# A change to a kernel

A Trainium2 kernel in raw Bass. Each change is traced through the code before it is run; then its result is given, and at the end why.

## The inputs

From the reference program:

~~~python
D_MODEL = 1024
BATCH = 1
SEQ = 128
DEPTH = 2
DEC_BATCH = 1
DEC_SEQ = 256
PAST_LEN = 128
GRID_W = 64
N_HEADS = 8
QK_NOPE = 64
QK_ROPE = 32
QK_DIM = QK_NOPE + QK_ROPE
V_DIM = 64
Q_LORA = 384
KV_LORA = 256
ROPE_THETA = 10000.0
Q_BLOCK = 128
LRU_WIDTH = 1024
LRU_BLOCKS = 8
LRU_BW = LRU_WIDTH // LRU_BLOCKS
CONV_W = 4
LRU_C = 8.0
FF_HIDDEN = -(-8 * D_MODEL // (3 * 256)) * 256
N_MOD = 6
EPS = 1e-6
OFF_KV = Q_LORA
OFF_KR = OFF_KV + KV_LORA
OFF_LX = OFF_KR + QK_ROPE
OFF_LG = OFF_LX + LRU_WIDTH
OFF_MG = OFF_LG + LRU_WIDTH
IN_COLS = OFF_MG + 2 * D_MODEL
kernel_name = "hybrid_mla_rglru_diffusion_step"
~~~

The reference program's inputs, by name, type and shape:

~~~text
x_prompt: float32 [1, 128, 1024]
x_sample: float32 [1, 256, 1024]
cache_ckv: float32 [1, 2, 128, 256]
cache_krope: float32 [1, 2, 128, 32]
state_lru_fwd: float32 [1, 2, 1024]
state_lru_bwd: float32 [1, 2, 1024]
c: float32 [1, 1024]
c_ctx: float32 [1024]
w_mod: float32 [2, 1024, 6144]
b_mod: float32 [2, 6144]
g_pre_mix: float32 [2, 1024]
g_post_mix: float32 [2, 1024]
g_pre_ffn: float32 [2, 1024]
g_post_ffn: float32 [2, 1024]
w_in: float32 [2, 1024, 4768]
g_q: float32 [2, 384]
w_q_up: float32 [2, 384, 768]
g_kv: float32 [2, 256]
w_kv_up: float32 [2, 256, 1024]
w_o_mla: float32 [2, 512, 1024]
conv_w: float32 [2, 4, 1024]
conv_b: float32 [2, 1024]
w_rg: float32 [2, 2, 8, 128, 128]
b_rg: float32 [2, 2, 1024]
w_ig: float32 [2, 2, 8, 128, 128]
b_ig: float32 [2, 2, 1024]
lru_lambda: float32 [2, 2, 1024]
w_o_lru: float32 [2, 1024, 1024]
w_out: float32 [2, 1024, 1024]
w_ffn_in: float32 [2, 1024, 5632]
w_ffn_out: float32 [2, 2816, 1024]
~~~

## The kernel

This version passes the check below. Parts that the changes do not touch are left out, as marked.

~~~python
from contextlib import ExitStack
import numpy as np
import concourse.bass as bass
from concourse import mybir
P = 128
D = 1024
DEPTH = 2
PAST = 128
HEADS = 8
NOPE, ROPE, VD = 64, 32, 64
QK = NOPE + ROPE
QL, KVL = 384, 256
LRU = 1024
FF = 2816
NMOD = 6
GRID_W = 64
EPS = 1e-6
TP, TS = 128, 256
T = TP + TS
TK = T + PAST
C = D // P
FC = FF // P
# ... lines 23 to 30 left out
F = mybir.dt.float32
FR = mybir.dt.float32r
ALU = mybir.AluOpType
ACT = mybir.ActivationFunctionType
AX = mybir.AxisListType
EXP_LN = "natural_log_exp_and_others"
GROUPS = ((0, slice(0, TP)), (1, slice(TP, T)))
# ... lines 38 to 47 left out
NA = sum(k for _, k in ROWS_A.values())
NB = sum(k for _, k in ROWS_B.values())
MODS = ((6, "qk", "st_qkv"), (7, "gg1", "small"), (8, "m2a", "outs"), (9, "m1a", "outs"), (4, "m1b", None), (5, "ol1", None))
SUMMED = (10, 0, 2)
LATE = (6, 8)
EARLY = 4
# ... lines 54 to 58 left out
TILES = (1, 2, 0)
FIRST_LOADS = ((0, 2, 0, 512), (0, 4, 512, 256), (2, 2, 0, 512), (4, 2, 0, 512), (4, 4, 512, 256), (6, 2, 0, 512),
# ... lines 61 to 66 left out
        self.job, self.kc, self.cols, self.split, self.parts = job, kc, cols, split, parts
def plan_loads():
    loads = []
    def mod(r, quarters):
# ... lines 71 to 73 left out
        if (job, i) in SUM_AT:
            r, k = SUM_AT[job, i]
            loads.append(Load(("sum", r), 1, 1024, False, [("rows", "w_mod", k, 1, r * 512, 1024, 0)]))
    def w(job, name, c0, cols=512, chunks=(2, 2, 2, 2), second=None, gates_after=None):
        k0 = 0
# ... lines 79 to 148 left out
        self.sem, self.known = sem, known
# ... lines 150 to 152 left out
    def step(self, *label, by=1, layer=None):
        self.count += by
        if label:
            self.also(*label, layer=layer)
        return self.sem, by
# ... lines 158 to 163 left out
def program(nc, A, plan):
    new_plan = {}
    with ExitStack() as ctx:
        def sb(name, shape, dt=F):
            return ctx.enter_context(nc.sbuf_tensor(name, shape, dt))
        def sem(name):
            return ctx.enter_context(nc.semaphore(name))
# ... lines 171 to 179 left out
        act_at = -(-nc.sbuf_base // 32) * 32
        sb("act", [P, 2 * C * T])
        hh = nc.alloc_sbuf_tensor_at("act_high", [P, C, T], FR, offset=act_at)
# ... lines 183 to 188 left out
        ident = sb("ident", [P, P])
# ... lines 190 to 199 left out
        par = sb("par", [P, NA + NB])
        mod = sb("mod", [P, NMOD * C, 2])
        scale1 = sb("scale1", [P, C, 2])
        scale2 = sb("scale2", [P, C, 2])
        ss = sb("sums", [P, 24])
# ... lines 205 to 207 left out
        def total(r, g):
            if r == 6:
                return late_sums[:, g, :]
            if r == EARLY:
                return early_sums[:, g, :]
            if (r, g) == (2, 1):
                return partials[:, :]
            flat, at = (qkv_flat, 0) if r >= 8 else (y_flat, 1024 * r)
            return flat[:, at + 1024 * g:at + 1024 * g + 1024]
# ... lines 217 to 223 stand in the diff
        epsc = sb("epsc", [P, 2])
        sq_all = sb("sq", [P, 4, T])
        sq = [sq_all[:, i, :] for i in range(4)]
        squares_out = [sq_all[:, :, :].rearrange("p c t -> p (c t)")[:, 512 * i:512 * i + 512] for i in range(3)]
        t = [sb(f"t{i}", [P, T]) for i in range(2)]
        rstd = sb("rstd", [P, T])
        latent_sq = [*(q[:, :] for q in sq), rstd[:, :]]
        negmax = sb("negmax", [P, 2])
        psums = sb("psums", [P, 2])
        prec = sb("prec", [P, 2])
        def region(name, at, shape, dt=F):
            return nc.alloc_sbuf_tensor_at(name, shape, dt, offset=arena_at + at)
        TB = T * 4
        hidh = region("hid_high", 0, [P, FC, T], FR)
        hidl = region("hid_low", FC * TB, [P, FC, T], FR)
# ... lines 239 to 270 left out
        gain_ffn = nc.alloc_sbuf_tensor_at("gain_ffn", [P, 2, D], F, offset=act_at + C * T * 4)
        ROWS = {which: [nc.alloc_sbuf_tensor_at(f"{name}_{which}", [P, 2, P], F, offset=at + 1024 * i)
                        for i, name in enumerate(("gain_bias", "gain_post", "gain_row"))]
# ... lines 274 to 280 stand in the diff
        late_sums = nc.alloc_sbuf_tensor_at("late_mod_sums", [P, 2, D], F, offset=act_at + 4096)
        gain_rows_out = nc.dram_tensor("gain_rows_out", [2 * DEPTH, 2, D], F, kind="Internal").ap()
        def qt(h):
# ... lines 284 to 288 left out
        ps = [ctx.enter_context(nc.psum_tensor(f"bank{i}", [P, 512], F)) for i in range(8)]
        tensor_done = steps("tensor_done")
        scalar_done = steps("scalar_done")
        vector_done = steps("vector_done")
# ... lines 293 to 296 left out
        cache_full = steps("cache_full")
        stored = steps("stored")
        gpsimd_done = steps("gpsimd_done")
# ... lines 300 to 306 stand in the diff
        start_pe = sem("start_pe")
        start_ac = sem("start_ac")
        start_gp = sem("start_gp")
        end_store = sem("end_store")
        def in_layer(l):
            def at(s, *label, prev=False):
                return s.sem, s.value(l - 1 if prev else l, *label)
            return at
        def last(l, s):
            return s.sem, s.count
# ... lines 317 to 352 left out
        def bank(job, b):
            return ps[4 * set_of[job] + b]
# ... lines 355 to 363 left out
        def runs(l, kind, r):
            if kind == "mod":
                return l == 0
            return r in GAINS["ffn"] or l + 1 < DEPTH
# ... lines 368 to 372 left out
            return [(r, k < 0) for r in jobs[k][1]]
        def first_rows(kind, q):
            return partials[:, 512 * (q % 2) + 256 * kind:512 * (q % 2) + 256 * kind + 256]
# ... lines 376 to 382 stand in the diff
        @block.sync
        def _(sp):
# ... lines 385 to 391 stand in the diff
                c0 = D * kind + 256 * q
                sp.dma_start(first_mod[:, 2 * q + kind, :, :], A["w_mod"][0:1, :, c0:c0 + 256].rearrange("a (k p) n -> p (a k) n", p=P)
                             ).then_inc(start_mod[kind][q], 16)
            def constants_in():
                for buf, name in ((rot, "rot"), (rep, "rep"), (reprot, "reprot"), (cos, "cos"), (sin, "sin")):
                    sp.dma_start(buf[:, :], A[name]).then_inc(start_const, 16)
            for l in range(DEPTH):
# ... lines 399 to 401 left out
                def vector_rows(l):
                    if l > 0:
                        sp.wait_ge(*in_layer(l - 1)(PE, "par"))
                        sp.sem_inc(sync_passed, 1)
                    for dst, rows in ((rows_a, ROWS_A), (rows_b, ROWS_B)):
                        for name, (r0, k) in rows.items():
# ... lines 408 to 414 left out
                            sp.dma_start(dst[r0:r0 + k, :], src).then_inc(*rows_full.step(by=16))
                    rows_full.also("all", layer=l)
                def gain_inputs(which):
# ... lines 418 to 420 left out
                    bias = A["b_mod"][l:l + 1, 512 * r0:512 * r0 + D]
                    post = A["g_post_mix" if which == "mix" else "g_post_ffn"][l:l + 1, :]
# ... lines 423 to 428 left out
                def early_inputs():
                    sp.wait_ge(*at(VE, "y", "mix", 0, 1))
                    sp.sem_inc(sync_passed, 1)
                    bias = A["b_mod"][l + 1:l + 2, 512 * EARLY:512 * EARLY + D]
# ... lines 433 to 438 left out
                def early_rows():
# ... lines 440 to 442 left out
                    dst = gain_rows_out[s:s + 1, :, :].rearrange("s g (h b n) -> (s g) h b n", h=2, b=4)
# ... lines 444 to 447 left out
                def gain_rows(which):
# ... lines 449 to 451 left out
                    dst = gain_rows_out[s:s + 1, :, :].rearrange("s g (h b n) -> (s g) h b n", h=2, b=4)
# ... lines 453 to 492 left out
                for n, load in enumerate(LOADS):
# ... lines 494 to 534 left out
                    if l == 0 and n < len(FIRST_LOADS):
                        k0, kc, c0, cols = FIRST_LOADS[n]
                        parts = [("rows", "w_in", k0, kc, OFF_LX + c0, cols, 0)]
                    for part in parts:
                        if part[0] == "rows":
                            _, name, k0, kc, c0, cols, o = part
                            width = load.kc * load.cols // kc
                            dst = slot[:, 0:load.kc * load.cols].rearrange("p (k n) -> p k n", n=width)
# ... lines 543 to 545 left out
                        else:
                            _, name, d, n0, o = part
                            dst = slot[:, o:o + 256].rearrange("p (n e) -> p n e", e=P)
# ... lines 549 to 551 left out
            for a in TILES:
                for h in range(2):
                    half = slice(512 * h, 512 * h + 512)
                    sp.wait_ge(*in_layer(DEPTH - 1)(VE, "x", "ffn", a, h))
                    if a == 0:
                        dst = A["y_prompt"].rearrange("b t d -> (b t) d")[:, half]
                    else:
                        dst = A["y_sample"][0:1, P * (a - 1):P * a, half].rearrange("b p d -> (b p) d")
# ... lines 560 to 595 left out
        def _(pe):
# ... lines 597 to 610 left out
            for l in range(DEPTH):
# ... lines 612 to 614 left out
                def banks_free(job):
                    for (s, *label), prev in reads_before(job):
                        pe.wait_ge(*at(s, *label, prev=prev))
# ... lines 618 to 673 left out
                def mod_fold(r):
# ... lines 675 to 680 left out
                def row_sums(o, pairs):
                    last = 4 * len(pairs) - 1
                    for n, r in enumerate(pairs):
                        pe.wait_ge(*at(VE, "summed", r))
                        for i in range(2):
                            for g in range(2):
                                m = 4 * n + 2 * i + g
                                for b in range(4):
                                    ins = nc.tensor.matmul(o[32 * b:32 * b + 32, :], one_row[:, 31 - m:63 - m],
                                                           total(r, g)[:, 512 * i + P * b:512 * i + P * b + P], start=m == 0, stop=m == last,
                                                           skip_group_check=True)
                    return ins
                def early_sums_out():
                    pe.wait_ge(*at(VE, "summed", EARLY))
                    for i in range(2):
                        for g in range(2):
                            for b in range(4):
                                ins = nc.tensor.matmul(bank("fi5", i)[32 * b:32 * b + 32, T:512], one_row[:, 31 - g:63 - g],
                                                       total(EARLY, g)[:, 512 * i + P * b:512 * i + P * b + P], start=False, stop=g == 1,
                                                       skip_group_check=True)
                    ins.then_inc(*PE.step("early_sums"))
                def next_sums():
                    row_sums(bank("fo_b", 3)[:, 0:P], SUMMED[1:]).then_inc(*PE.step("next_sums"))
                def next_turned():
# ... lines 705 to 714 stand in the diff
                        pe.wait_ge(*at(VE, "partial", 5))
                        pe.wait_ge(*at(VE, "mix", 7))
                        for i, r in enumerate(GAINS[which]):
                            for b in range(4):
                                ins = nc.tensor.matmul(o[32 * b:32 * b + 32, P * i:P * i + P], rep[:, 0:32],
                                                       partial[PARTIAL[r]][:, P * b:P * b + P], start=True, stop=True,
                                                       skip_group_check=True)
                    else:
                        pe.wait_ge(*at(VE, "summed", 10))
                        for i, r in enumerate(GAINS[which]):
                            for g in range(2):
                                for b in range(4):
                                    ins = nc.tensor.matmul(o[32 * b:32 * b + 32, P * i:P * i + P], one_row[:, 31 - g:63 - g],
# ... lines 728 to 734 stand in the diff
                    def products(a, h, i):
                        n = loads[2 * i + h]
                        s = SIDX[n] % SPL
                        view = [w[:, :].rearrange("p (k n) -> p k n", n=512) for w in (wh[s], wl[s])]
                        toks = slice(P * a, P * a + P)
                        o = token_bank(job, a, h)[:, :]
                        for kk in range(2):
                            k = 2 * i + kk
                            nc.tensor.matmul(o, high[:, k, toks], view[0][:, kk, :], start=k == 0, stop=False)
                            nc.tensor.matmul(o, high[:, k, toks], view[1][:, kk, :], start=False, stop=False)
                            ins = nc.tensor.matmul(o, low[:, k, toks], view[0][:, kk, :], start=False, stop=k == 2 * pairs - 1)
                        return ins
                    for i in range(pairs - 2):
                        pe.wait_ge(*at(VE, "low", loads[2 * i]))
                        pe.wait_ge(*at(VE, ready, 2 * i + 1))
                        if i == 0:
                            for h in range(2):
                                pe.wait_ge(*at(VE, "low", loads[h]))
# ... lines 753 to 757 left out
                        else:
                            for h in range(2):
                                pe.wait_ge(*at(VE, "low", loads[2 * i + h]))
                                for a in TILES:
                                    ins = products(a, h, i)
                                ins.then_inc(*PE.step("used", loads[2 * i + h]))
                        if i in after:
                            after[i]()
                    for a in TILES:
                        for h in range(2):
                            for i in (pairs - 2, pairs - 1):
                                pe.wait_ge(*at(VE, ready, 2 * i + 1))
# ... lines 770 to 777 stand in the diff
                def turn_first(lp, pre, job):
                    atp = in_layer(lp)
                    for c in (0, 1):
                        turned(atp, pre, job, c, (1,), "turn_first", layer=lp)
                    for c in (0, 1):
                        turned(atp, pre, job, c, (2,), "turn_sample", layer=lp)
                    pe.wait_ge(*at(VE, "y", {"ffn": "mix", "mix": "ffn"}[pre], 0, 1))
                    for a in (1, 2):
# ... lines 786 to 793 stand in the diff
                        turned(atp, pre, job, c, (0,), "turned", layer=lp)
                    turn_next(lp, pre, job, 4)
                def turn_next(lp, pre, job, c):
                    atp = in_layer(lp)
                    pe.wait_ge(*atp(VE, "hfull", pre, c - (4 if c < 6 else 2)))
                    turned(atp, pre, job, c, TILES, "turned", layer=lp)
# ... lines 800 to 804 left out
                def first_product(kinds, q):
                    if q == 1:
                        pe.wait_ge(*at(AC, "moved", 6))
                    elif q > 1:
                        pe.wait_ge(*at(VE, "first", 1, q - 1))
                    for kind in kinds:
                        pe.wait_ge(start_mod[kind][q], 16)
                        o = first_sums(kind, q)
                        for k in range(C):
                            quad = slice(32 * (k % 4), 32 * (k % 4) + 32)
                            ins = nc.tensor.matmul(o[quad, :], cs[:, k, :], first_mod[:, 2 * q + kind, k, :], start=k < 4, stop=k >= 4,
# ... lines 816 to 832 stand in the diff
                    hooks = {16: lambda: first_product((0, 1), q + 1), 24: lambda: first_fold((0, 1), q + 1)} if q < 3 else {}
                    def product(o, weights, acts, c, last=False):
                        if count[0] in hooks:
                            hooks[count[0]]()
                        count[0] += 1
                        return nc.tensor.matmul(o[:, 0:T], weights, acts, start=last is None and c == 0, stop=bool(last))
                    for n, job, banks, base in ((FIRST_WIDE[q], "lx0", range(4), 0), (FIRST_PAIR[q // 2], "lx1", range(2), 0)):
                        s = n % SPL
                        k0, kc, _, cols = FIRST_LOADS[n]
                        high, low = ([w[:, 0:kc * cols].rearrange("p (k n) -> p k n", n=cols)] for w in (wh[s], wl[s]))
                        pe.wait_ge(*at(AC, "high", n))
                        for c in (2 * q, 2 * q + 1):
                            pe.wait_ge(*at(AC, "hh", "mix", c))
                            for g in banks:
                                product(bank(job, g), high[0][:, c - k0, P * g:P * g + P], hh[:, c, :], c, None)
                            pe.wait_ge(*at(VE, "low", n))
# ... lines 849 to 858 left out
                def first_rest():
                    for half, n in enumerate(FIRST_REST):
                        s = n % SPL
                        high, low = (w[:, :].rearrange("p (k n) -> p k n", n=256) for w in (wh[s], wl[s]))
# ... lines 863 to 879 left out
                if l == 0:
                    for a in range(3):
# ... lines 882 to 885 left out
                        for c in range(4):
                            turned(at, "mix", "fo", c, (a,), "turned" if a == 2 else f"turned{a}", layer=0)
                    pe.wait_ge(*at(rows_full, "all"))
                    nc.tensor.transpose(ps[0][:, 0:NA], rows_a[0:NA, :], ident[0:NA, 0:NA])
                    nc.tensor.transpose(ps[0][:, NA:NA + NB], rows_b[0:NB, :], ident[0:NB, 0:NB]).then_inc(*PE.step("par"))
                    first_fold((0,), 0)
                    def late_turned(c):
                        pe.wait_ge(*at(AC, "moved", (c - 4, c - 2)[c > 5]))
                        turned(at, "mix", "fo", c, range(3), "turned", layer=0)
                    late_turned(4)
# ... lines 896 to 903 stand in the diff
                    first_rest()
                else:
                    split_job("lx0", hh, hl, ready=(VE, "h", "mix"), ready_high=(AC, "hh", "mix"), between=turn_between(l, "mix", "fo", {3: (5,), 11: (6,), 15: (7,)}))
                    split_job("lx1", hh, hl)
                def gate_block(c):
# ... lines 909 to 911 left out
                    pe.wait_ge(*at(VE, "low", n))
                    banks_free(f"gate{c}")
# ... lines 914 to 933 left out
                def latent_norms():
                    banks_free("st_qkv")
                    pe.wait_ge(*at(VE, "latent_sum", "q"))
                    nc.tensor.matmul(bank("st_qkv", 0)[:, 0:T], ones[:, :], latent_sq[0], start=True, stop=True).then_inc(*PE.step())
                    pe.wait_ge(*at(VE, "latent_sum", "kv"))
# ... lines 939 to 944 stand in the diff
                    pe.wait_ge(start_const, 16 * 5)
                    mod_fold(7)
                    for k in range(KC):
                        nc.tensor.transpose(bank("small", 0)[:, k * P:k * P + P], cache_c[:, k * P:k * P + P], ident[:, :])
                    nc.tensor.transpose(bank("small", 1)[:, 0:P], cache_k[:, :, :].rearrange("p q r -> p (q r)"), ident[:, :]
# ... lines 950 to 1129 left out
                token_job("wo", hh, hl, "mix_low", {0: lambda: gain_sums("mix", "wo")} if l == 0 else {}, lambda: pe.wait_ge(*at(VE, "mix", 5)))
                turn_first(l, "ffn", "wo")
                for j in range(FC // 2):
                    split_job(f"fi{j}", hh, hl, ready=(VE, "h", "ffn") if j == 0 else None, ready_high=(AC, "hh", "ffn"),
                              between=turn_between(l, "ffn", "wo", {3: (5,), 11: (6,), 15: (7,)}) if j == 0 else None,
                              after={1: early_sums_out} if j == 5 and l + 1 < DEPTH else None)
                def output_sums():
# ... lines 1137 to 1144 stand in the diff
        def _(ac):
            ac.wait_ge(start_pe, 2)
            ac.wait_ge(start_gp, 7)
            nc.scalar.activation(cs[:, :, 0:2], ps[7][:, 0:2 * C].rearrange("p (g c) -> p c g", g=2), ACT.Silu
                                 ).then_inc(start_ac, 1)
            ac.sem_inc(AC.sem, 1)
            made = [0]
            used = [0, []]
            for l in range(DEPTH):
# ... lines 1154 to 1156 left out
                def highs(job, i, ahead=0, layer=l):
                    upto = layer * len(SPLIT) + SIDX[of_job(job)[i]] + ahead
                    while made[0] <= upto:
# ... lines 1160 to 1163 left out
                        ac.wait_ge(*atm(PE, "used", SPLIT[m - SPL], prev=m < SPL))
                        for high, w in pieces(LOADS[n], wh[m % SPL], raw[m % RAW]):
                            nc.scalar.activation(high, w, ACT.Copy).then_inc(*AC.step())
# ... lines 1167 to 1232 left out
                def inverse_root(which, src, n, dst=rstd):
# ... lines 1234 to 1236 left out
                    nc.scalar.activation(dst[:, :], dst[:, :], ACT.Exp, scale=-0.5).then_inc(*AC.step("rstd", which))
                def make_high(dst, src, label, *out):
                    ac.wait_ge(*label)
                    nc.scalar.activation(dst, src, ACT.Copy).then_inc(*AC.step(*out))
                def decay_power():
                    ac.wait_ge(*at(VE, "abslam"))
                    nc.scalar.activation(lam[0][:, :], lam[1][:, :], ACT.Exp, scale=-1.0).then_inc(*AC.step("explam"))
# ... lines 1244 to 1246 left out
                if l == 0:
# ... lines 1248 to 1253 left out
                    def move(chunks):
                        for c in chunks:
                            ac.wait_ge(*at(PE, "turned", "mix", c))
                            nc.scalar.activation(moved(c), turn_bank("fo", c)[:, 0:T], ACT.Copy).then_inc(*AC.step("moved", c))
# ... lines 1258 to 1263 stand in the diff
                        if q == 1:
# ... lines 1265 to 1273 stand in the diff
                else:
                    decay_power()
                    highs("lx1", 0)
                    decay_logarithm()
                highs("lx1", 3)
                def conv_centre(b):
                    for c in range(4 * b, 4 * b + 4):
                        ac.wait_ge(*at(PE, f"lx{b}", c % 4))
                        nc.scalar.activation(xc[:, c, :], bank(f"lx{b}", c % 4)[:, 0:T], ACT.Identity,
                                             scale=par_col("conv_w", 2 * C + c), bias=par_col("conv_b", c)
# ... lines 1284 to 1295 left out
                def lru_gates(b, after):
                    for j in range(4):
# ... lines 1298 to 1300 left out
                        for q in range(4):
                            ac.wait_ge(*at(PE, "gate", c, q))
                            dst = (r_ if q < 2 else i_)[:, q % 2, j, :]
                            nc.scalar.activation(dst, bank(f"gate{c}", q)[:, 0:T], ACT.Sigmoid,
                                                 bias=par_col("b_rg" if q < 2 else "b_ig", C * (q % 2) + c)
# ... lines 1306 to 1308 left out
                        for d in range(2):
                            nc.scalar.activation(tau[:, d, j, :], r_[:, d, j, :], ACT.Tanh,
                                                 scale=half_decay[:, C * d + c:C * d + c + 1]).then_inc(*AC.step())
# ... lines 1312 to 1481 left out
        def _(ve):
# ... lines 1483 to 1485 left out
            for l in range(DEPTH):
# ... lines 1487 to 1489 left out
                def own():
                    ve.wait_ge(*last(l, VE))
# ... lines 1492 to 1541 left out
                def mod_result(r):
# ... lines 1543 to 1545 left out
                    ve.wait_ge(*at(PE, "fold", r))
# ... lines 1547 to 1550 left out
                    rows = mod[:, 4 * r:4 * r + 4, :]
                    for g, o in enumerate(fold_tiles(r)):
                        nc.vector.tensor_reduce(rows[:, g, :], o.rearrange("p (q m) -> p m q", q=4)[:, 0:2, :], AX.X, ALU.add
                                                ).then_inc(*VE.step())
                    own()
                    bias = par[:, 4 * r:4 * r + 4].rearrange("p (g a) -> p g a", a=1).to_broadcast([P, 4, 2])
                    nc.vector.tensor_tensor(rows, rows, bias, ALU.add).then_inc(*VE.step("mod", r))
                def next_rows_out():
# ... lines 1559 to 1566 stand in the diff
                    nc.vector.tensor_tensor(mod[:, 4 * r:4 * r + 16, :].rearrange("p (r b) g -> p r b g", b=4), rows, bias, ALU.add
                                            ).then_inc(*VE.step())
                def next_mods():
                    ve.wait_ge(*at(PE, "next_turned"))
# ... lines 1571 to 1577 stand in the diff
                    ve.wait_ge(*at(PE, "gain_sums", which))
                    sums = bank(f"{job}_b", 2)[:, 0:2 * P].rearrange("p (h n) -> p h n", h=2)
                    nc.vector.tensor_tensor(row[:, :, :], sums, bias[:, :, :], ALU.add).then_inc(*VE.step())
                    own()
                    nc.vector.tensor_tensor(row[:, :, :], row[:, :, :], post[:, :, :], ALU.mult).then_inc(*VE.step("gain_rows", which))
                def early_rows():
                    bias, post, row = EARLY_ROWS
                    ve.wait_ge(*at(gain_full, "early_inputs"))
                    for i in range(2):
                        ve.wait_ge(*at(PE, "fi5", i))
                        nc.vector.tensor_tensor(row[:, i, :], bank("fi5", i)[:, T:512], bias[:, i, :], ALU.add).then_inc(*VE.step())
                    own()
                    nc.vector.tensor_tensor(row[:, :, :], row[:, :, :], post[:, :, :], ALU.mult).then_inc(*VE.step("early_rows"))
                def vec2(name):
                    return par_cols(name).rearrange("p (g a) -> p g a", a=1).to_broadcast([P, C, 2])
                def gain(dst, m, name, label, chunks=slice(0, C)):
                    own()
                    nc.vector.scalar_tensor_tensor(out=dst[:, chunks, :], in0=mod[:, m * C + chunks.start:m * C + chunks.stop, :], scalar=1.0,
                                                   in1=vec2(name)[:, chunks, :], op0=ALU.add, op1=ALU.mult).then_inc(*VE.step(*label))
                def shifted(pre, lp, job, dst_scale, shift, c, g):
                    toks = GROUPS[g][1]
                    src = moved(c) if (pre, lp) == ("mix", 0) else turn_bank(job, c)
                    nc.vector.tensor_scalar(t[c % 2][:, toks], src[:, toks], dst_scale[:, c, g:g + 1],
                                            mod[:, shift * C + c, g:g + 1], ALU.mult, ALU.add).then_inc(*VE.step())
                def normalise(pre, lp, job, next_job, dst_scale, shift, after, chunks=range(C), early=()):
                    atp = in_layer(lp)
                    def low(c):
# ... lines 1605 to 1634 left out
                def residual(job, post, pre, lp):
                    gains = GAIN[post]
                    def y(a, h):
                        half = slice(512 * h, 512 * h + 512)
                        ve.wait_ge(*at(AC, "ysq", post, a, h))
                        nc.vector.tensor_tensor(ytok[:, a, half], token_bank(job, a, h)[:, :], gains[:, min(a, 1), half], ALU.mult
                                                ).then_inc(*VE.step("y", post, a, h))
                    def add(a, h):
                        half = slice(512 * h, 512 * h + 512)
                        ve.wait_ge(*at(AC, "y_root", post, a))
                        ve.wait_ge(*at(VE, "y", post, a, h))
                        nc.vector.scalar_tensor_tensor(out=x[:, a, half], in0=ytok[:, a, half], scalar=ss[:, 18 + a:19 + a], in1=x[:, a, half],
                                                       op0=ALU.mult, op1=ALU.add).then_inc(*VE.step("x", post, a, h))
                    own()
                    ve.wait_ge(*at(gain_full, "spread", post))
                    for a in TILES:
                        if a == 0 and pre is not None:
                            scaled(pre, lp, 1)
                        y(a, 0)
# ... lines 1654 to 1661 stand in the diff
                        ve.wait_ge(*in_layer(lp)(AC, "first_half", pre))
                        nc.vector.tensor_scalar(ss[:, 15:16], ss[:, 6:7], 1.0 / D, EPS, ALU.mult, ALU.add
                                                ).then_inc(*VE.step("first_half", pre, layer=lp))
                def first_copy(kind, q):
                    ve.wait_ge(*at(PE, "first", kind, q))
                    nc.vector.tensor_copy(first_rows(kind, q), first_sums(kind, q)).then_inc(*VE.step("first", kind, q))
                def first_copies(q):
                    ve.wait_ge(*at(PE, "first", 1, q))
                    nc.vector.tensor_copy(partials[:, 512 * (q % 2):512 * (q % 2) + 512], ps[6][:, :]).then_inc(*VE.step("first", 0, q))
# ... lines 1671 to 1681 stand in the diff
                        shifted("mix", 0, "fo", scale1, 0, c, g)
# ... lines 1683 to 1688 stand in the diff
                    nc.vector.tensor_scalar(lam[3][:, :], par_cols("lru_lambda"), -1.0, None, ALU.mult).then_inc(*VE.step())
                    own()
                    nc.vector.tensor_tensor(lam[1][:, :], lam[3][:, :], par_cols("lru_lambda"), ALU.max).then_inc(*VE.step("abslam"))
                def decay_sum():
                    ve.wait_ge(*at(AC, "explam"))
                    nc.vector.tensor_scalar(lam[2][:, :], lam[0][:, :], 1.0, None, ALU.add).then_inc(*VE.step("onelam"))
                def decay_result():
                    ve.wait_ge(*at(AC, "lnlam"))
                    own()
                    nc.vector.tensor_scalar(lam[2][:, :], lam[2][:, :], -1.0, TINY, ALU.add, ALU.add).then_inc(*VE.step())
                    nc.vector.tensor_scalar(lam[1][:, :], lam[1][:, :], TINY, None, ALU.add).then_inc(*VE.step())
# ... lines 1700 to 1705 left out
                    nc.vector.scalar_tensor_tensor(out=lam[3][:, :], in0=lam[3][:, :], scalar=0.0, in1=lam[0][:, :],
                                                   op0=ALU.max, op1=ALU.add).then_inc(*VE.step())
# ... lines 1708 to 1740 left out
                def xc_low(c):
                    ve.wait_ge(*at(AC, "xc_high", c))
                    nc.vector.tensor_tensor(xcl[:, c % 2, :], xc[:, c, :], xch[:, c % 2, :].bitcast(F), ALU.subtract
                                            ).then_inc(*VE.step("xc_low", c))
# ... lines 1745 to 1750 stand in the diff
                        for g, toks in GROUPS:
                            a, b = toks.start, toks.stop
                            dst = slice(a - min(off, 0), b - max(off, 0))
                            frm = slice(dst.start + off, dst.stop + off)
                            ve.wait_ge(VE.sem, VE.count - (1 if i else 0))
                            nc.vector.scalar_tensor_tensor(out=xc[:, c, dst], in0=lruh[:, c, frm], scalar=par_col("conv_w", tap * C + c),
                                                           in1=xc[:, c, dst], op0=ALU.mult, op1=ALU.add).then_inc(*VE.step())
                    VE.also("conv", c)
                def scans(c, j):
# ... lines 1760 to 1763 left out
                    for g, toks in GROUPS:
                        init = 0.0 if g == 0 else par_col("state_lru_fwd", c)
                        nc.vector.tensor_tensor_scan(tau[:, 0, j, toks], r_[:, 0, j, toks], i_[:, 0, j, toks], init,
                                                     ALU.mult, ALU.add).then_inc(*VE.step())
                    for g, toks in GROUPS:
                        init = 0.0 if g == 0 else par_col("state_lru_bwd", c)
                        nc.vector.tensor_tensor_scan(tau[:, 1, j, toks][:, ::-1], r_[:, 1, j, toks][:, ::-1],
                                                     i_[:, 1, j, toks][:, ::-1], init, ALU.mult, ALU.add).then_inc(*VE.step())
# ... lines 1772 to 1828 left out
                nc.vector.tensor_tensor(latent_sq[0], latent_sq[0], latent_sq[1], ALU.add).then_inc(*VE.step())
                nc.vector.tensor_tensor(latent_sq[QC], latent_sq[QC], latent_sq[QC + 1], ALU.add).then_inc(*VE.step("latent_sum", "kv"))
                own()
                nc.vector.tensor_tensor(latent_sq[0], latent_sq[0], latent_sq[2], ALU.add).then_inc(*VE.step("latent_sum", "q"))
# ... lines 1833 to 1839 left out
                gated(7)
                lows("m2a", 2)
                mod_partial(7)
# ... lines 1843 to 1848 stand in the diff
                input_scales(6)
                lows("m2b", 1)
                scans(5, 1)
                input_scales(7)
# ... lines 1853 to 1988 left out
                    nc.vector.tensor_tensor(ybuf[:, c, :], ybuf[:, c, :], t[c % 2][:, :], ALU.add).then_inc(*VE.step("mix", c))
# ... lines 1990 to 2003 left out
                def hid_low(c):
# ... lines 2005 to 2028 left out
                lows("fo", 10)
                gain_rows("ffn", "fo")
                if l + 1 < DEPTH:
                    next_rows_out()
                lows("fo", 15)
                if l + 1 < DEPTH:
                    next_mods()
# ... lines 2036 to 2042 stand in the diff
                    normalise("mix", l + 1, "fo", "lx0", scale1, 0, {1: 1, 3: 2, 5: 3}, early=(0, 1))
    return {n: s.labels for n, s in new_plan.items()}
_INS = ["x_prompt", "x_sample", "cache_ckv", "cache_krope", "state_lru_fwd", "state_lru_bwd", "c", "c_ctx", "w_mod", "b_mod",
        "g_pre_mix", "g_post_mix", "g_pre_ffn", "g_post_ffn", "w_in", "g_q", "w_q_up", "g_kv", "w_kv_up", "w_o_mla",
        "conv_w", "conv_b", "w_rg", "b_rg", "w_ig", "b_ig", "lru_lambda", "w_o_lru", "w_out", "w_ffn_in", "w_ffn_out"]
_OUTS = [("y_prompt", (1, TP, D)), ("y_sample", (1, TS, D)), ("new_ckv", (1, DEPTH, TP, KVL)),
         ("new_krope", (1, DEPTH, TP, ROPE)), ("new_lru_fwd", (1, DEPTH, LRU)), ("new_lru_bwd", (1, DEPTH, LRU))]
def constants():
# ... lines 2051 to 2062 left out
    return {"ident": np.eye(P, dtype=np.float32), "rot": np.kron(np.eye(k, dtype=np.float32), turn),
            "rep": np.tile(np.eye(ROPE, dtype=np.float32), (k, k)), "reprot": np.tile(turn, (k, k)),
            "fold": np.tile(np.eye(32, 2, dtype=np.float32), (P // 32, 1)), "cos": np.cos(ang).astype(np.float32), "sin": np.sin(ang).astype(np.float32)}
def tensors(nc, arrays):
    A = {n: nc.dram_tensor(f"in_{n}", a.shape, F, kind="ExternalInput").ap() for n, a in arrays.items()}
    A.update({n: nc.dram_tensor(f"out_{n}", shape, F, kind="ExternalOutput").ap() for n, shape in _OUTS})
# ... lines 2069 to 2080 left out
~~~

## The check

Each version is built for the chip and then run in the instruction-level simulator with its race detector on. The run must end, and the outputs must be finite and agree with the reference within bounds. A version can fail by a data race, a semaphore race, a deadlock, NaN or inf, wrong values, a read of memory that it has not written, or a refusal by the build. The simulator fills memory that was never written with NaN and refuses most reads of bytes that still belong to an earlier tile.

## Change 1, to the kernel above

~~~diff
--- before.py
+++ after.py
@@ -217,7 +217,6 @@
         cs = sb("cs", [P, C, 32])
         partials = sb("mod_partial", [P, 1024])
         partial = [partials[:, 512 * i:512 * i + 512] for i in range(2)]
-        fold = sb("mod_fold", [P, 2])
         lam = [sb(f"lam{i}", [P, 2 * C]) for i in range(6)]
         half_decay, ndecay = lam[4], lam[5]
         hst = sb("hst", [P, 2, C])
@@ -274,7 +273,7 @@
                 for which, at in (("mix", arena_at + keys_at), ("ffn", act_at))}
         GAIN = {"mix": gain_mix, "ffn": gain_ffn}
         next_rows = nc.alloc_sbuf_tensor_at("next_mod_rows", [P, P], F, offset=act_at + 3072)
-        late_rows = nc.alloc_sbuf_tensor_at("late_mod_rows", [P, P], F, offset=act_at + 3584)
+        late_rows = partials[:, 0:P]
         early_sums = region("early_mod_sums", 36 * TB, [P, 2, D])
         EARLY_ROWS = [region(f"early_{name}", 36 * TB + 8 * D + 1024 * i, [P, 2, P])
                       for i, name in enumerate(("gain_bias", "gain_post", "gain_row"))]
@@ -300,7 +299,6 @@
         PE, AC, VE, GP = tensor_done, scalar_done, vector_done, gpsimd_done
         sync_passed = sem("sync_passed")
         start_load = sem("start_load")
-        start_fold = sem("start_fold")
         start_const = sem("start_const")
         start_mod = [[sem(f"start_{name}{q}") for q in range(4)] for name in ("shift", "scale")]
         start_x = [sem(f"start_x{g}") for g in range(2)]
@@ -376,7 +374,7 @@
         def first_sums(kind, q):
             return ps[2 + kind][:, 0:256] if q == 0 else ps[6][:, 256 * kind:256 * kind + 256]
         def first_places(q):
-            return ps[1][:, 0:8] if q == 0 else ps[7][:, 0:8]
+            return ps[1] if q == 0 else ps[7]
         def moved(c):
             return qkv[:, c, :] if c < 6 else sq[c - 6]
         block = ctx.enter_context(nc.Block())
@@ -385,7 +383,6 @@
             sp.dma_start(cache_c[0:C, 0:P], A["c_ctx"].rearrange("(n p) -> n p", p=P)).then_inc(start_load, 16)
             sp.dma_start(cache_c[C:2 * C, 0:P], A["c"].rearrange("b (n p) -> (b n) p", p=P)).then_inc(start_load, 16)
             sp.dma_start(ident[:, :], A["ident"]).then_inc(start_load, 16)
-            sp.dma_start(fold[:, :], A["fold"]).then_inc(start_fold, 16)
             sp.dma_start(x[:, 0, :], A["x_prompt"].rearrange("b t d -> (b t) d")).then_inc(start_x[0], 16)
             sp.dma_start(x[:, 1:3, :], A["x_sample"].rearrange("b (a p) d -> p (b a) d", p=P)).then_inc(start_x[1], 16)
             def first_mods(kind, q):
@@ -705,10 +702,10 @@
                     pe.wait_ge(*at(VE, "next_rows"))
                     nc.tensor.transpose(bank("fo_b", 3)[:, P:2 * P], next_rows[:, :], ident[:, :]).then_inc(*PE.step("next_turned"))
                 def late_sums_out():
-                    row_sums(bank("fo_b", 2)[:, T:512], LATE).then_inc(*PE.step("late_sums"))
+                    row_sums(bank("lx0", 3)[:, T:512], LATE).then_inc(*PE.step("late_sums"))
                 def late_rows_turned():
                     pe.wait_ge(*at(VE, "late_rows"))
-                    nc.tensor.transpose(bank("fo_b", 3)[:, T:512], late_rows[:, :], ident[:, :]).then_inc(*PE.step("late_turned"))
+                    nc.tensor.transpose(bank("st_qkv", 2)[:, 0:P], late_rows, ident[:, :]).then_inc(*PE.step("late_turned"))
                 def gain_sums(which, job):
                     o = bank(f"{job}_b", 2)
                     if which == "mix":
@@ -728,7 +725,7 @@
                                                            total(10, g)[:, 512 * i + P * b:512 * i + P * b + P], start=g == 0, stop=g == 1,
                                                            skip_group_check=True)
                     ins.then_inc(*PE.step("gain_sums", which))
-                def token_job(job, high, low, ready, after, begin_b, behind_first=None):
+                def token_job(job, high, low, ready, after, begin_b):
                     loads = of_job(job)
                     pairs = len(loads) // 2
                     banks_free(f"{job}_a")
@@ -770,8 +767,6 @@
                                 pe.wait_ge(*at(VE, "low", loads[2 * i + h]))
                                 ins = products(a, h, i)
                             ins.then_inc(*PE.step(job, a, h))
-                            if (a, h) == (TILES[0], 1) and behind_first is not None:
-                                behind_first()
                             if a == TILES[-1]:
                                 for i in (pairs - 2, pairs - 1):
                                     PE.also("used", loads[2 * i + h])
@@ -786,8 +781,10 @@
                         for c in (2, 3):
                             turned(atp, pre, job, c, (a,), f"turn{a}", layer=lp)
                     unread, acts = {"ffn": ("fi0", hh), "mix": ("lx0", hidh)}[pre]
-                    for i in range(10):
-                        nc.tensor.matmul(bank(unread, i % 4)[:, 0:T], acts[:, i % 2, 0:P], acts[:, 2 + i % 4, :], start=True, stop=True)
+                    if pre == "mix":
+                        late_sums_out()
+                    for i in range(10 if pre == "ffn" else 2):
+                        nc.tensor.matmul(bank(unread, i % 4 if pre == "ffn" else i % 3)[:, 0:T], acts[:, i % 2, 0:P], acts[:, 2 + i % 4, :], start=True, stop=True)
                     for c in range(4):
                         if c < 2:
                             pe.wait_ge(*atp(VE, "sample", pre, c))
@@ -816,17 +813,16 @@
                                                    skip_group_check=True)
                         ins.then_inc(*PE.step("first", kind, q))
                 def first_fold(kinds, q):
-                    pe.wait_ge(start_fold, 16)
                     if q == 1:
                         pe.wait_ge(*at(AC, "moved", 7))
                     elif q > 1:
                         pe.wait_ge(*at(VE, "added", 1, q - 1))
                     for kind in kinds:
                         pe.wait_ge(*at(VE, "first", kind, q))
-                        o = first_places(q)[:, 4 * kind:4 * kind + 4]
                         for g in range(2):
-                            ins = nc.tensor.matmul(o[:, 2 * g:2 * g + 2], first_rows(kind, q)[:, P * g:P * g + P], fold[:, :],
-                                                   start=kind == 0 and g == 0, stop=True, skip_group_check=True)
+                            at_col = 256 * kind + P * g
+                            ins = nc.tensor.transpose(first_places(q)[:, at_col:at_col + P], first_rows(kind, q)[:, P * g:P * g + P],
+                                                      ident[:, :])
                         ins.then_inc(*PE.step("first_fold", kind, q))
                 def first_piece(q):
                     count = [0]
@@ -896,8 +892,8 @@
                     late_turned(5)
                     first_product((1,), 0)
                     late_turned(6)
+                    first_fold((1,), 0)
                     late_turned(7)
-                    first_fold((1,), 0)
                     unread_products(6, ps[0])
                     for q in range(4):
                         first_piece(q)
@@ -939,6 +935,8 @@
                     nc.tensor.matmul(bank("st_qkv", 1)[:, 0:T], ones[:, :], latent_sq[QC], start=True, stop=True
                                      ).then_inc(*PE.step("latent_norms"))
                     mod_fold(6)
+                    if l > 0:
+                        late_rows_turned()
                 def keys():
                     banks_free("small")
                     pe.wait_ge(*at(cache_full, "all"))
@@ -1137,8 +1135,8 @@
                     gain_sums("ffn", "fo")
                     if l + 1 < DEPTH:
                         next_sums()
-                token_job("fo", hidh, hidl, "hid_low", {2: output_sums, **({4: next_turned, 8: late_sums_out} if l + 1 < DEPTH else {})},
-                          lambda: banks_free("fo_b"), late_rows_turned if l + 1 < DEPTH else None)
+                token_job("fo", hidh, hidl, "hid_low", {2: output_sums, **({4: next_turned} if l + 1 < DEPTH else {})},
+                          lambda: banks_free("fo_b"))
                 if l + 1 < DEPTH:
                     turn_first(l + 1, "mix", "fo")
         @block.scalar
@@ -1258,6 +1256,12 @@
                     def first_high(c):
                         ac.wait_ge(*at(VE, "hfull", "mix", c))
                         nc.scalar.activation(hh[:, c, :], t[c % 2][:, :], ACT.Copy).then_inc(*AC.step("hh", "mix", c))
+                    def direct_high(c):
+                        ac.wait_ge(*at(VE, "scale1", c // 2))
+                        for g, toks in GROUPS:
+                            ins = nc.scalar.activation(hh[:, c, toks], moved(c)[:, toks], ACT.Identity, scale=scale1[:, c, g:g + 1],
+                                                       bias=mod[:, c, g:g + 1])
+                            ins.then_inc(*AC.step(*(("hh", "mix", c) if g == 1 else ())))
                     move(range(6))
                     for q in range(4):
                         highs("lx0", 0, ahead=FIRST_WIDE[q])
@@ -1265,9 +1269,11 @@
                             decay_power()
                         elif q == 2:
                             decay_logarithm()
-                        first_high(2 * q)
                         if q == 0:
+                            direct_high(0)
                             move((6, 7))
+                        else:
+                            first_high(2 * q)
                         first_high(2 * q + 1)
                         if q % 2 == 0:
                             highs("lx0", 0, ahead=FIRST_PAIR[q // 2])
@@ -1559,8 +1565,9 @@
                     ve.wait_ge(*at(PE, "next_sums"))
                     nc.vector.tensor_copy(next_rows[:, :], bank("fo_b", 3)[:, 0:P]).then_inc(*VE.step("next_rows"))
                 def late_rows_out():
-                    ve.wait_ge(*at(PE, "late_sums"))
-                    nc.vector.tensor_copy(late_rows[:, :], bank("fo_b", 2)[:, T:512]).then_inc(*VE.step("late_rows"))
+                    ve.wait_ge(*at(PE, "late_sums", prev=True))
+                    ve.wait_ge(*at(PE, "lx0", 3))
+                    nc.vector.tensor_copy(late_rows, bank("lx0", 3)[:, T:512]).then_inc(*VE.step("late_rows"))
                 def turned_mods(turned, r):
                     rows = turned.rearrange("p (b m) -> p b m", b=4)[:, :, 0:8].rearrange("p b (r g) -> p r b g", g=2)
                     bias = par[:, 4 * r:4 * r + 16].rearrange("p (r b a) -> p r b a", b=4, a=1).to_broadcast([P, 4, 4, 2])
@@ -1571,7 +1578,7 @@
                     turned_mods(bank("fo_b", 3)[:, P:2 * P], 0)
                 def late_mods():
                     ve.wait_ge(*at(PE, "late_turned"))
-                    turned_mods(bank("fo_b", 3)[:, T:512], 6)
+                    turned_mods(bank("st_qkv", 2)[:, 0:P], 6)
                 def gain_rows(which, job):
                     bias, post, row = ROWS[which]
                     ve.wait_ge(*at(gain_full, "inputs", which))
@@ -1654,8 +1661,6 @@
                         if a == 0 and pre is not None:
                             scaled(pre, lp, 2)
                         y(a, 1)
-                        if (post, a) == ("ffn", TILES[0]) and pre is not None:
-                            late_mods()
                         add(a, 0)
                         add(a, 1)
                     if pre is not None:
@@ -1671,11 +1676,15 @@
                     VE.also("first", 1, q)
                 def first_add(kinds, q):
                     ve.wait_ge(*at(PE, "first_fold", kinds[-1], q))
-                    for kind in kinds:
-                        c = C * kind + 2 * q
-                        bias = par[:, c:c + 2].rearrange("p (g a) -> p g a", a=1).to_broadcast([P, 2, 2])
-                        o = first_places(q)[:, 4 * kind:4 * kind + 4].rearrange("p (g c) -> p g c", c=2)
-                        nc.vector.tensor_tensor(mod[:, c:c + 2, :], o, bias, ALU.add).then_inc(*VE.step("added", kind, q))
+                    n, k0 = len(kinds), kinds[0]
+                    sums = scale2[:, 2 * k0:2 * k0 + 2 * n, :]
+                    o = first_places(q)[:, 256 * k0:256 * k0 + 256 * n].rearrange("p (x q m) -> p x m q", x=2 * n, q=4)[:, :, 0:2, :]
+                    nc.vector.tensor_reduce(sums, o, AX.X, ALU.add).then_inc(*VE.step())
+                    own()
+                    bias = par[:, 0:2 * C].rearrange("p (k c a) -> p k c a", k=2, a=1)[:, k0:k0 + n, 2 * q:2 * q + 2, :]
+                    dst = mod[:, 0:2 * C, :].rearrange("p (k c) g -> p k c g", k=2)[:, k0:k0 + n, 2 * q:2 * q + 2, :]
+                    nc.vector.tensor_tensor(dst, sums.rearrange("p (k c) g -> p k c g", k=n), bias.to_broadcast([P, n, 2, 2]), ALU.add
+                                            ).then_inc(*VE.step("added", kinds[-1], q))
                 def first_shift(c):
                     ve.wait_ge(*at(AC, "moved", c))
                     for g in range(2):
@@ -1683,6 +1692,8 @@
                     VE.also("hfull", "mix", c)
                 def first_low(c):
                     ve.wait_ge(*at(AC, "hh", "mix", c))
+                    if c == 0:
+                        ve.wait_ge(*at(VE, "hfull", "mix", c))
                     nc.vector.tensor_tensor(hl[:, c, :], t[c % 2][:, :], hh[:, c, :].bitcast(F), ALU.subtract
                                             ).then_inc(*VE.step("h", "mix", c))
                 def decay_exponent():
@@ -1745,6 +1756,8 @@
                 def branch_inputs(b):
                     for k in range(4 * b, 4 * b + 4):
                         ve.wait_ge(*at(AC, "conv", k))
+                        if k == 3 and l > 0:
+                            late_rows_out()
                         nc.vector.tensor_copy(lruh[:, k, :], bank(f"lx{b}", k % 4)[:, 0:T]).then_inc(*VE.step("lx", k))
                 def convolve(c):
                     for i, (tap, off) in enumerate(((0, -2), (1, -1), (3, 1))):
@@ -1843,6 +1856,8 @@
                 input_scales(4)
                 lows("m2a", 3)
                 input_scales(5)
+                if l > 0:
+                    late_mods()
                 mod_result(6)
                 scans(4, 0)
                 lows("m2b", 0)
@@ -2036,7 +2051,6 @@
                     gain(scale1, 1, "g_pre_mix", ("scale1",))
                 lows("fo", -1)
                 if l + 1 < DEPTH:
-                    late_rows_out()
                     lows("lx0", 0, layer=l + 1)
                 residual("fo", "ffn", *(("mix", l + 1) if l + 1 < DEPTH else (None, None)))
                 if l + 1 < DEPTH:
~~~

### Trace

**Step 1. Hunks in order.**
- `fold` (SBUF) and `start_fold` go, with the DMA and the wait.
- `late_rows` moves from `act_at + 3584` to `partials[:, 0:P]`.
- `first_places` returns all of ps[1] (q = 0) or ps[7].
- `late_sums_out` writes `bank("lx0", 3)[:, T:512]`; `late_rows_turned` writes `bank("st_qkv", 2)[:, 0:P]`.
- `token_job` loses `behind_first`.
- `turn_first("mix")` calls `late_sums_out` and cuts the unread matmuls from 10 to 2.
- `first_fold` transposes with `ident`; the kind-1, q = 0 call moves ahead of `late_turned(7)`.
- `latent_norms` calls `late_rows_turned` for l > 0.
- ScalarE gets `direct_high(0)` in place of `first_high(0)`.
- `late_rows_out` and `late_mods` move into layer 1; `first_add` reduces through `scale2`; `first_low(0)` gains a wait.

**Step 2. Removed `fold`.** Does another reader remain? The printed uses were in `first_fold` only. `mod_fold` is partly left out, but its reader reduces `o.rearrange("p (q m) -> p m q", q=4)[:, 0:2, :]`, the shape of a transpose, not of a product with `fold`. The only printed wait on `start_fold` was in `first_fold` and leaves with it.

**Step 3. Arithmetic of `first_fold` and `first_add`.** `first_sums` rows are 32·(k%4) + m, with m = 0, 1 the two groups. A transpose of 128 columns gives, per column on a partition, 128 entries ordered (quadrant, m). They land at 256·kind + 128·g. For kinds (0, 1), n = 2 and k0 = 0: 512 columns become x = 4, q = 4, m = 32; the slice is [P, 4, 2, 4] and the reduce gives [P, 4, 2], index (kind, chunk, group). For kind 1 alone, columns 256:512 go to `scale2[:, 2:4, :]`. Destination `mod` at (k, 2q + chunk, group) matches the former C·kind + 2q, and so does the `par` bias; q = 3 takes chunks 6 and 7. Operands are fp32, with one PSUM input in the reduce and none in the add, which is legal on VectorE. `own()` stands between the reduce and the add that reads it.

`scale2` is scratch: could a later q overwrite it too early? The two q = 0 halves are disjoint, and `gain` starts with `own()`. The true `scale2` depends on mod chunks 32 to 39, which come much later.

**Step 4. Labels.** Only `("added", kinds[-1], q)` is marked now. The printed waiter asks for `("added", 1, q - 1)` with q > 1, made by kinds (0, 1). No printed wait names kind 0.

**Step 5. Banks ps[1] and ps[7].** Filling a whole bank: who holds the other columns? For q = 1, ps[7] waits for `moved` 7, so the turned chunk has been read. For q = 2 and 3 it waits for `added` 1, q−1, so VectorE has finished its read. For q = 0, the next writer of ps[1] is the lx0 product, waiting for `hh` 0, which waits for `scale1` 0, after the add. Can the kind-1 transposes meet VectorE's kind-0 read in ps[1]? They wait for `("first", 1, 0)`; whether the kind-0 add precedes that copy on VectorE is in left-out lines. The move past `late_turned(7)` drops only a ScalarE wait, so it removes no VectorE ordering. A transpose clears bits, not data, as the Trainium skill states on its PSUM page, so earlier halves survive.

**Step 6. `direct_high(0)`.** It reads `moved(0)`, `scale1[:, 0]` and `mod[:, 0]`. Is the ScalarE write of `moved(0)` complete? PE waits for `moved` 0 in `late_turned(4)`, then issues the kind-1 fold; VectorE adds and makes `scale1`; ScalarE waits for that. The chain closes without relying on queue order. The shift in `mod` precedes `scale1` in the VectorE count. Both groups are written, and the second carries the label. The left-out VectorE caller supplies `("scale1", 0)`; it is not printed.

Could the rounding differ between `hh` and t? `first_low` subtracts `hh` from t, so the pair still sums to t. It now waits for both `hh` 0 and `hfull` 0, replacing the order that came through ScalarE.

Deadlock? ScalarE waits for `scale1` 0 before `move((6, 7))`. The fold needed sits after `late_turned(6)`, which waits for `moved` 4, already issued in `move(range(6))`. There is no cycle.

**Step 7. `late_sums_out` in layer 0's last turn.** It runs after the wait on `("y", "ffn", 0, 1)`. y of the last tile follows every earlier y, and each y waits for `ysq`, so both readers of the token banks are done. The two unread matmuls take banks 0 and 1 and miss bank 3.

Are the sources intact later in time? `late_sums` lies at act_at + 4096 to 12288, and `hh` chunk 2 covers 3072 to 4608. Chunk 2 of layer 1 needs its tile-0 turn, issued on PE after these matmuls; matmuls complete in program order. Chunks 0 and 1 end at 3072. `total(8)` is `qkv_flat`, 2048 floats. Could `ytok`, now written before the read, lie there? Its declaration is left out. It holds 3·1024 floats, whereas `qkv` with six chunks of 384 holds 2304, so it does not fit; `y_flat` has the 3072. No alias is shown.

**Step 8. Survival to the read.** Layer 1's lx0 matmul starts in bank 3 on columns 0:T. The start clears bits over the bank; the data at T:512 stays readable, and nothing accumulates there again. `late_rows_out` waits for `late_sums` with prev=True (layer 0) and `("lx0", 3)`, then reads after `conv` 3. VectorE's `("lx", 3)` copy of the same bank follows it, so a later writer waiting on that label also waits for this read.

**Step 9. `late_rows` in `partials`.** The last earlier reader is `total(2, 1)` in `next_sums`. It precedes `late_sums` on PE, which VectorE waits for. `runs` confines the "mod" partials to layer 0. `late_rows_turned` waits for `("late_rows")` at layer 1, where the step is now made.

**Step 10. `st_qkv` bank 2.** The transpose follows `banks_free("st_qkv")`; the norms use banks 0 and 1. `late_mods` waits for `late_turned`. Its VectorE place is directly before `mod_result(6)`, and its producer directly follows `mod_fold(6)`, so the wait has the same direction and no cycle arises. Before a later job reuses bank 2, is the read awaited? The table behind `reads_before` is left out; in layer 1 `("mod", 6)` has no run. VectorE's `lows("m2b", 0)` comes after `late_mods`, so whatever PE issues behind its wait for that low is ordered. An earlier job in that bank set cannot be excluded from the printed lines.

**Step 11. Use of the late modulations.** They fill `mod` 24 to 39, the ffn shift and scale. Layer 0 obtains these from results 6 to 9 at this place or later, so the `scale2` gain follows. `par` already holds layer 1.

**Step 12. Weighing.** No printed line produces a fault. The riskiest new access is the read of lx0 bank 3, columns T:512, closed by `ve.wait_ge(*at(PE, "lx0", 3))` and the following `("lx", 3)` step. The remaining doubt is the reuse of `st_qkv` bank 2, which would be a data race. The forecast is a pass.

Verdict before the run: it passes the check (chance of passing: 73 in 100).

### Result

The version passed the check. It also gave the right result on a Trainium2 chip.

## Why change 1 passed

A near version failed with a data race:

~~~text
RaceCondition: Single-core race (core 0)
READ(t0) without proper synchronization with prior op WRITE(t0) which is DVE instruction #15, but this READ is only synchronized with DVE instructions through #14.
Prior Instruction I-12190 : DVE TensorScalarPtr wait:S[scalar_done]>=17 out=[dt.float32@t0_set:[[384, 128], [1, 128]]] in=[dt.float32@qkv_set:[[2304, 128], [1, 128]], dt.float32@scale1_set:[[16, 128], [1, 1]], dt.float32@mod_set:[[96, 128], [1, 1]]] op0=AluOpType.mult reverse0=False op1=AluOpType.add reverse1=False apply_transpose=False is_tensor_scalar_addr=False is_scalar_tensor_tensor=False is_tensor_tensor_scan=False negate_second_output=False  update:S[vector_done]++1
[cut]
~~~

From that version to this one:

~~~diff
--- before.py
+++ after.py
@@ -218,5 +218,4 @@
         partials = sb("mod_partial", [P, 1024])
         partial = [partials[:, 512 * i:512 * i + 512] for i in range(2)]
-        fold = sb("mod_fold", [P, 2])
         lam = [sb(f"lam{i}", [P, 2 * C]) for i in range(6)]
         half_decay, ndecay = lam[4], lam[5]
@@ -301,5 +300,4 @@
         sync_passed = sem("sync_passed")
         start_load = sem("start_load")
-        start_fold = sem("start_fold")
         start_const = sem("start_const")
         start_mod = [[sem(f"start_{name}{q}") for q in range(4)] for name in ("shift", "scale")]
@@ -386,5 +384,4 @@
             sp.dma_start(cache_c[C:2 * C, 0:P], A["c"].rearrange("b (n p) -> (b n) p", p=P)).then_inc(start_load, 16)
             sp.dma_start(ident[:, :], A["ident"]).then_inc(start_load, 16)
-            sp.dma_start(fold[:, :], A["fold"]).then_inc(start_fold, 16)
             sp.dma_start(x[:, 0, :], A["x_prompt"].rearrange("b t d -> (b t) d")).then_inc(start_x[0], 16)
             sp.dma_start(x[:, 1:3, :], A["x_sample"].rearrange("b (a p) d -> p (b a) d", p=P)).then_inc(start_x[1], 16)
@@ -1696,4 +1693,6 @@
                 def first_low(c):
                     ve.wait_ge(*at(AC, "hh", "mix", c))
+                    if c == 0:
+                        ve.wait_ge(*at(VE, "hfull", "mix", c))
                     nc.vector.tensor_tensor(hl[:, c, :], t[c % 2][:, :], hh[:, c, :].bitcast(F), ALU.subtract
                                             ).then_inc(*VE.step("h", "mix", c))
~~~

The easiest place to break was t[0], written and read on VectorE. `first_shift(0)` writes it; `first_low(0)` reads `t[c % 2][:, :]`. In the parent kernel `first_high(0)` waited for `hfull` 0 before making `hh` 0, so VectorE's wait on `hh` 0 also proved the t[0] writes complete. `direct_high(0)` reads `moved(0)` and waits only for `scale1` 0, so `hh` 0 no longer proves that. The added line `ve.wait_ge(*at(VE, "hfull", "mix", c))`, under `if c == 0:`, restores the order. Other chunks still go through `first_high`.

The near version lacked that line. Its message names the prior write: a DVE TensorScalarPtr writing 128 columns of `t0_set` from `qkv_set`, with `scale1_set` and `mod_set`, which is the prompt part (128 of 384 columns) of a shift. The READ's instruction is cut off; likely it is `first_low(0)`. It was synchronised through #14, while the write is #15. The other differing lines only remove the unused `fold`, its DMA and its semaphore.

The rule comes from the message and from the Trainium skill's VectorE page: the DRAIN does not make a same-engine read-after-write safe; a semaphore wait does. The chip gave the right result for this version; the near version on a chip is not run.

The trace in hindsight. Step 6 decided it: it saw that `first_low` "now waits for both `hh` 0 and `hfull` 0, replacing the order that came through ScalarE". Steps 5 (bank holders, VectorE order), 6 (caller of `scale1` 0), 7 (whether `ytok` shares bytes), 10 (bank set reuse) and 11 (place of results 8 and 9) rested on left-out lines or inference. The simulator pass settles the `st_qkv` bank 2 doubt and the `ytok` one for the checker; the chip run gave right values.

To carry over. When a conversion is rerouted to read a buffer's source instead of the buffer, check whether its completion label was also what ordered another engine's own later read of that buffer. On VectorE a write followed by a read of the same bytes still needs a semaphore wait that proves the write complete, directly or through another engine, or an explicit drain.
